# Start-up reordering: norm rows on the ACT DMA queue, the first weight unit split in four, and filler matmuls on the tensor engine

A Trainium2 kernel in raw Bass, reviewed for correctness before it was run.

## The reference

~~~python
import jax, jax.numpy as jnp
from jax import lax
import numpy as np
D_MODEL = 1024
BATCH = 1
SEQ = 256
DEPTH = 1
DEC_BATCH = 8
DEC_SEQ = 16
PAST_LEN = 128
CHUNK = 64
D_RNN = D_MODEL
N_LRU_BLOCKS = 16
LRU_BLOCK = D_RNN // N_LRU_BLOCKS
CONV_WIDTH = 4
LRU_C = 8.0
MLP_CHUNK = 128
N_MLP_GROUPS = 4
MLP_GROUP_DIM = D_MODEL // 8
D_MLP = N_MLP_GROUPS * MLP_GROUP_DIM
SPLITS = (D_RNN, 2 * D_RNN, 2 * D_RNN + D_MLP, 2 * D_RNN + 2 * D_MLP, 2 * D_RNN + 2 * D_MLP + D_MODEL)
N_IN = 2 * D_RNN + 2 * D_MLP + 2 * D_MODEL
N_EXPERTS = 32
TOP_K = 4
D_EXPERT = D_MODEL
SWIGLU_LIMIT = 7.0
SWIGLU_ALPHA = 1.702
MOE_BLOCK = 128
RMS_EPS = 1e-6
LN_EPS = 1e-5
kernel_name = "hawk_gmlp_moe_streaming_step"
def rms_norm(x, g):
    xf = x.astype(jnp.float32)
    y = xf * lax.rsqrt(jnp.mean(xf * xf, axis=-1, keepdims=True) + RMS_EPS)
    return (y * g.astype(jnp.float32)).astype(x.dtype)
def layer_norm(x, g, b):
    xf = x.astype(jnp.float32)
    mu = jnp.mean(xf, axis=-1, keepdims=True)
    xc = xf - mu
    y = xc * lax.rsqrt(jnp.mean(xc * xc, axis=-1, keepdims=True) + LN_EPS)
    return (y * g.astype(jnp.float32) + b.astype(jnp.float32)).astype(x.dtype)
def causal_conv(xb, buf, conv_w, conv_b):
    S = xb.shape[1]
    xp = jnp.concatenate([buf.astype(xb.dtype), xb], axis=1)
    y = conv_b
    for k in range(CONV_WIDTH):
        y = y + xp[:, k:k + S] * conv_w[k]
    return y, xp[:, -(CONV_WIDTH - 1):]
def rg_lru(xc, h0, start, w_rg, b_rg, w_ig, b_ig, lru_lambda):
    B, S, _ = xc.shape
    xblk = xc.reshape(B, S, N_LRU_BLOCKS, LRU_BLOCK)
    r = jax.nn.sigmoid((jnp.einsum('bshi,hij->bshj', xblk, w_rg).reshape(B, S, D_RNN) + b_rg).astype(jnp.float32))
    i = jax.nn.sigmoid((jnp.einsum('bshi,hij->bshj', xblk, w_ig).reshape(B, S, D_RNN) + b_ig).astype(jnp.float32))
    log_a = -LRU_C * r * jax.nn.softplus(-lru_lambda.astype(jnp.float32))
    a = jnp.exp(log_a)
    mult = jnp.sqrt(jnp.maximum(1.0 - jnp.exp(2.0 * log_a), 0.0))
    pos = start + jnp.arange(S)
    mult = jnp.where((pos == 0)[None, :, None], 1.0, mult)
    bterm = mult * i * xc.astype(jnp.float32)
    bterm = bterm.at[:, 0].add(a[:, 0] * h0.astype(jnp.float32))
    def combine(left, right):
        a1, b1 = left
        a2, b2 = right
        return a1 * a2, a2 * b1 + b2
    _, h = lax.associative_scan(combine, (a, bterm), axis=1)
    return h, h[:, -1]
def chunk_spatial_mix(v, w_s, b_s):
    B, S = v.shape[0], v.shape[1]
    n_chunks = -(-S // MLP_CHUNK)
    pad = n_chunks * MLP_CHUNK - S
    vp = jnp.pad(v, ((0, 0), (0, pad), (0, 0), (0, 0)))
    vp = vp.reshape(B, n_chunks, MLP_CHUNK, N_MLP_GROUPS, MLP_GROUP_DIM)
    mask = jnp.tril(jnp.ones((MLP_CHUNK, MLP_CHUNK), dtype=bool))
    ws = jnp.where(mask[None], w_s, 0)
    out = jnp.einsum('gts,bcsgd->bctgd', ws, vp) + b_s.T[None, None, :, :, None]
    return out.reshape(B, n_chunks * MLP_CHUNK, N_MLP_GROUPS, MLP_GROUP_DIM)[:, :S]
def mixer(xn, conv_buf, h0, start, w_in, conv_w, conv_b, w_rg, b_rg, w_ig, b_ig, lru_lambda,
          ln_v_g, ln_v_b, w_s, b_s, w_proj_a, w_proj_b, w_out):
    B, S, _ = xn.shape
    z = xn @ w_in
    xa, ga, u, v, gate_a, gate_b = jnp.split(z, SPLITS, axis=-1)
    xc, new_buf = causal_conv(xa, conv_buf, conv_w, conv_b)
    h, h_last = rg_lru(xc, h0, start, w_rg, b_rg, w_ig, b_ig, lru_lambda)
    ya = (h * jax.nn.gelu(ga.astype(jnp.float32))).astype(xn.dtype) @ w_proj_a
    u = jax.nn.gelu(u)
    v = layer_norm(jax.nn.gelu(v), ln_v_g, ln_v_b)
    vmix = chunk_spatial_mix(v.reshape(B, S, N_MLP_GROUPS, MLP_GROUP_DIM), w_s, b_s).reshape(B, S, D_MLP)
    yb = (u * vmix) @ w_proj_b
    merged = jax.nn.sigmoid(gate_a) * ya + jax.nn.sigmoid(gate_b) * yb
    return merged @ w_out, new_buf, h_last, v
def moe(x2d, w_router, b_router, w_gate_up, b_gate_up, w_down, b_down):
    T, D = x2d.shape
    n_assign = T * TOP_K
    n_blocks = -(-(n_assign + N_EXPERTS * (MOE_BLOCK - 1)) // MOE_BLOCK)
    n_rows = n_blocks * MOE_BLOCK
    logits = (x2d @ w_router + b_router).astype(jnp.float32)
    top_logits, top_idx = lax.top_k(logits, TOP_K)
    gates = jax.nn.softmax(top_logits, axis=-1)
    flat_e = top_idx.reshape(-1).astype(jnp.int32)
    order = jnp.argsort(flat_e)
    sorted_e = flat_e[order]
    counts = jnp.bincount(flat_e, length=N_EXPERTS)
    padded = (counts + MOE_BLOCK - 1) // MOE_BLOCK * MOE_BLOCK
    grp_start = jnp.cumsum(counts) - counts
    pad_end = jnp.cumsum(padded)
    pad_start = pad_end - padded
    dest = pad_start[sorted_e] + jnp.arange(n_assign) - grp_start[sorted_e]
    row_tok = jnp.full((n_rows,), T, jnp.int32).at[dest].set((order // TOP_K).astype(jnp.int32))
    row_gate = jnp.zeros((n_rows,), jnp.float32).at[dest].set(gates.reshape(-1)[order])
    blk_exp = jnp.minimum(jnp.searchsorted(pad_end, jnp.arange(n_blocks) * MOE_BLOCK, side='right'), N_EXPERTS - 1)
    x_pad = jnp.concatenate([x2d, jnp.zeros((1, D), x2d.dtype)], axis=0)
    def expert_block(args):
        tok, e = args
        hb = x_pad[tok]
        gu = (hb @ w_gate_up[e] + b_gate_up[e]).astype(jnp.float32)
        gate, up = gu[:, :D_EXPERT], gu[:, D_EXPERT:]
        gate = jnp.minimum(gate, SWIGLU_LIMIT)
        up = jnp.clip(up, -SWIGLU_LIMIT, SWIGLU_LIMIT)
        act = (up + 1.0) * (gate * jax.nn.sigmoid(SWIGLU_ALPHA * gate))
        return (act.astype(x2d.dtype) @ w_down[e] + b_down[e]).astype(jnp.float32)
    outs = lax.map(expert_block, (row_tok.reshape(n_blocks, MOE_BLOCK), blk_exp))
    y = jnp.zeros((T + 1, D), jnp.float32).at[row_tok].add(outs.reshape(n_rows, D) * row_gate[:, None])
    return y[:T].astype(x2d.dtype)
def layer(x, conv_buf, h0, start, norm1_g, w_in, conv_w, conv_b, w_rg, b_rg, w_ig, b_ig, lru_lambda,
          ln_v_g, ln_v_b, w_s, b_s, w_proj_a, w_proj_b, w_out, norm2_g, w_router, b_router,
          w_gate_up, b_gate_up, w_down, b_down):
    B, S, D = x.shape
    mix, new_buf, h_last, v_rows = mixer(rms_norm(x, norm1_g), conv_buf, h0, start, w_in, conv_w, conv_b,
                                         w_rg, b_rg, w_ig, b_ig, lru_lambda, ln_v_g, ln_v_b, w_s, b_s,
                                         w_proj_a, w_proj_b, w_out)
    x = x + mix
    x = x + moe(rms_norm(x, norm2_g).reshape(B * S, D), w_router, b_router,
                w_gate_up, b_gate_up, w_down, b_down).reshape(B, S, D)
    return x, new_buf, h_last, v_rows
def setup_inputs(seed: int = 0) -> dict:
    key = jax.random.key(seed)
    ks = iter(jax.random.split(key, 40))
    def nrm(shape, scale):
        return jax.random.normal(next(ks), shape, jnp.float32) * scale
    u_a = jax.random.uniform(next(ks), (DEPTH, D_RNN), jnp.float32, minval=0.9, maxval=0.999)
    return {
        "x_prompt": nrm((BATCH, SEQ, D_MODEL), 1.0),
        "x_sample": nrm((DEC_BATCH, DEC_SEQ, D_MODEL), 1.0),
        "state_conv": nrm((DEPTH, DEC_BATCH, CONV_WIDTH - 1, D_RNN), 1.0),
        "state_h": nrm((DEPTH, DEC_BATCH, D_RNN), 0.5),
        "norm1_g": 1.0 + nrm((DEPTH, D_MODEL), 0.02),
        "w_in": nrm((DEPTH, D_MODEL, N_IN), D_MODEL ** -0.5),
        "conv_w": nrm((DEPTH, CONV_WIDTH, D_RNN), CONV_WIDTH ** -0.5),
        "conv_b": nrm((DEPTH, D_RNN), 0.01),
        "w_rg": nrm((DEPTH, N_LRU_BLOCKS, LRU_BLOCK, LRU_BLOCK), LRU_BLOCK ** -0.5),
        "b_rg": nrm((DEPTH, D_RNN), 0.01),
        "w_ig": nrm((DEPTH, N_LRU_BLOCKS, LRU_BLOCK, LRU_BLOCK), LRU_BLOCK ** -0.5),
        "b_ig": nrm((DEPTH, D_RNN), 0.01),
        "lru_lambda": jnp.log(u_a) - jnp.log1p(-u_a),
        "ln_v_g": 1.0 + nrm((DEPTH, D_MLP), 0.02),
        "ln_v_b": nrm((DEPTH, D_MLP), 0.01),
        "w_s": nrm((DEPTH, N_MLP_GROUPS, MLP_CHUNK, MLP_CHUNK), MLP_CHUNK ** -0.5),
        "b_s": 1.0 + nrm((DEPTH, N_MLP_GROUPS, MLP_CHUNK), 0.1),
        "w_proj_a": nrm((DEPTH, D_RNN, D_MODEL), D_RNN ** -0.5),
        "w_proj_b": nrm((DEPTH, D_MLP, D_MODEL), D_MLP ** -0.5),
        "w_out": nrm((DEPTH, D_MODEL, D_MODEL), D_MODEL ** -0.5),
        "norm2_g": 1.0 + nrm((DEPTH, D_MODEL), 0.02),
        "w_router": nrm((DEPTH, D_MODEL, N_EXPERTS), D_MODEL ** -0.5),
        "b_router": nrm((DEPTH, N_EXPERTS), 0.01),
        "w_gate_up": nrm((DEPTH, N_EXPERTS, D_MODEL, 2 * D_EXPERT), D_MODEL ** -0.5),
        "b_gate_up": nrm((DEPTH, N_EXPERTS, 2 * D_EXPERT), 0.01),
        "w_down": nrm((DEPTH, N_EXPERTS, D_EXPERT, D_MODEL), D_EXPERT ** -0.5),
        "b_down": nrm((DEPTH, N_EXPERTS, D_MODEL), 0.01),
        "final_norm_g": 1.0 + nrm((D_MODEL,), 0.02),
    }
def reference(x_prompt, x_sample, state_conv, state_h, norm1_g, w_in, conv_w, conv_b, w_rg, b_rg,
              w_ig, b_ig, lru_lambda, ln_v_g, ln_v_b, w_s, b_s, w_proj_a, w_proj_b, w_out, norm2_g,
              w_router, b_router, w_gate_up, b_gate_up, w_down, b_down, final_norm_g):
    yp, ys = x_prompt, x_sample
    conv_p, h_p, conv_s, h_s, v_s = [], [], [], [], []
    for l in range(DEPTH):
        lp = (norm1_g[l], w_in[l], conv_w[l], conv_b[l], w_rg[l], b_rg[l], w_ig[l], b_ig[l], lru_lambda[l],
              ln_v_g[l], ln_v_b[l], w_s[l], b_s[l], w_proj_a[l], w_proj_b[l], w_out[l], norm2_g[l],
              w_router[l], b_router[l], w_gate_up[l], b_gate_up[l], w_down[l], b_down[l])
        nb = yp.shape[0]
        yp, buf_p, hl_p, _ = layer(yp, jnp.zeros((nb, CONV_WIDTH - 1, D_RNN), yp.dtype),
                                   jnp.zeros((nb, D_RNN), jnp.float32), 0, *lp)
        conv_p.append(buf_p)
        h_p.append(hl_p)
        ys, buf_s, hl_s, v_rows = layer(ys, state_conv[l], state_h[l], PAST_LEN, *lp)
        conv_s.append(buf_s)
        h_s.append(hl_s)
        v_s.append(v_rows)
    y_prompt = rms_norm(yp, final_norm_g)
    y_sample = rms_norm(ys, final_norm_g)
    return (y_prompt, y_sample, jnp.stack(conv_p), jnp.stack(h_p), jnp.stack(conv_s), jnp.stack(h_s), jnp.stack(v_s))
_drawn_inputs = setup_inputs
def setup_inputs(seed=0):
    import zlib
    import numpy as np
    out = dict(_drawn_inputs(seed))
    spreads = {}
    factors = {'b_rg': 23.801,
     'b_ig': 15.854,
     'ln_v_g': 2.831,
     'ln_v_b': 4.607,
     'b_gate_up': 8.0,
     'b_down': 8.0,
     'final_norm_g': 9.685}
    for name, (base, spread) in spreads.items():
        noise = np.random.default_rng([zlib.crc32(name.encode()), seed]).standard_normal(out[name].shape)
        drawn = base * np.exp(spread * noise) if base else spread * noise
        out[name] = __import__('jax').numpy.asarray(drawn.astype(out[name].dtype))
    for name, factor in factors.items():
        out[name] = (out[name] * factor).astype(out[name].dtype)
    return out
~~~

## The kernel before

This version passed the check below.

Parts that the change does not touch are left out, as marked.

~~~python
from contextlib import ExitStack
import concourse.bass as bass
from concourse import mybir
ALU = mybir.AluOpType
ACT = mybir.ActivationFunctionType
F32 = mybir.dt.float32
F32R = mybir.dt.float32r
BF16 = mybir.dt.bfloat16
I32 = mybir.dt.int32
U32 = mybir.dt.uint32
AX_X = mybir.AxisListType.X
P = 128
D = 1024
CB = D // P
SEQ = 256
ST, SF = 8, 16
T = SEQ + ST * SF
TT = T // P
CW = 4
PADP = CW - 1 + SEQ
PADS = CW - 1 + SF
DM = 512
MG = DM // P
NE = 32
TOPK = 4
LIMIT, ALPHA = 7.0, 1.702
RMS_EPS, LN_EPS = 1e-6, 1e-5
KB = 4
UC = 512
MIX_RING = 2
MIX_SPLIT = 3
SLOTS = 64
RING_AT = (65536, 73728, 81920, 90112, 155648, 163840, 49152, 57344, 0, 8192, 16384, 24576, 32768, 40960, 139264, 147456)
RINGS = len(RING_AT)
IN_CHUNKS = [5, 0, 1, 2, 3, 4, 6, 7, 8, 9]
NZ = len(IN_CHUNKS) - 1
Z_U = 2
PB_U = Z_U + 2 * NZ
PA_U = PB_U + 2
WO_U = PA_U + 4
MIX_U = WO_U + 4
EXP_U = 12
WIDE_RANKS, SOLO_RANK, HALF_RANK = ((2, NE - 1), (3, NE - 2)), 4, NE - 3
PAIR_RANKS = [(r, r + 1) for r in range(5, HALF_RANK - 1, 2)]
PAIR, SOLO, HALF, WIDE = ((64, 0), (64, 1)), ((128, 0),), ((64, 0), (64, 0)), ((96, 0), (32, 1))
UNITS = ([((0, 1), PAIR)] + [(r, PAIR) for r in PAIR_RANKS[0:3]] + [(r, WIDE) for r in WIDE_RANKS] + [(r, PAIR) for r in PAIR_RANKS[3:5]]
         + [((SOLO_RANK,), SOLO)] + [(r, PAIR) for r in PAIR_RANKS[5:10]] + [((HALF_RANK,), HALF)] + [(r, PAIR) for r in PAIR_RANKS[10:12]])
NU = len(UNITS)
LAST = NU - 1
OVER_AT = 4
SOLO_AT = [shape for _, shape in UNITS].index(SOLO)
FINE = (0, SOLO_AT, SOLO_AT + 1)
LOADS = [EXP_U * sum(len(r) for r, _ in UNITS[:i_]) for i_ in range(NU + 1)]
PLACES = LOADS
OVER_STEP = 2 * SLOTS
OVER_SLOTS = tuple((PLACES[OVER_AT] + m_) % RINGS for m_ in range(0, EXP_U, 2))
OVER_ROWS = 5
TABLE_ROWS = {1: (0, 5), 2: (10, 15), 3: (20,)}
LAST_ORDER = ((0, 0), (1, 0), (2, 0), (0, 1), (1, 1), (2, 1))
OVER_GROUP = 8
OVER_GROUPS = -(-(T * TOPK // (SLOTS + 1)) // OVER_GROUP)
OVER_N = OVER_GROUP * OVER_GROUPS + 1
COMBINE_BANKS = (4, 6, 4)
# ... lines 64 to 71 left out
FAR = 1000.0
G1_R, CBIAS_R, BRG_R, BIG_R, LAM_R, CONVW_R = 0, 8, 16, 24, 32, 40
N2_R = CONVW_R + CW * CB
ROWS = N2_R + CB
LOGIT_BANKS = (4, 5, 7)
POS_BANKS, COUNT_BANK = (4, 1, 0), 5
# ... lines 78 to 82 left out
):
    base = (nc.sbuf_base + 31) // 32 * 32
    with ExitStack() as ctx:
        def at(name, offset, shape, dt=F32):
            return nc.alloc_sbuf_tensor_at(name, shape, dt, offset=base + offset)
        def sem(name):
            return ctx.enter_context(nc.semaphore(name))
# ... lines 90 to 149 left out
        fnb = at("fnb", 205824, [P, D])
        rows = at("rows", 209920, [ROWS, P])
        ident = at("ident", 210432, [P, P])
        iota_s = at("iota_s", 209920, [P, P])
        cols = at("cols", 210944, [P, N2_R])
        tri = at("tri", 211232, [P, P], BF16)
        small = at("small", 211488, [P, 320])
# ... lines 157 to 186 left out
        groups = at("groups", 189184, [1, OVER_GROUPS])
        group_n = at("group_n", 189216, [1, 1])
        over_v = at("over_v", 188416, [1, 3 * NE])
        xn2 = at("xn2", 126976, [P, TT, D])
        squares = at("squares", 201728, [P, D])
        squares3 = at("squares3", 126976, [P, 2, UC])
        lam8 = small[:, 128:152]
        bn = small[:, 152:170].rearrange("p (t k) -> p t k", k=6)
        bnm = small[:, 170:176].rearrange("p (t k) -> p t k", k=2)
        rt = small[:, 192:256]
        n2c = small[:, 256:264]
        n2p = small[:, 264:272]
        ps = ctx.enter_context(nc.psum_tensor("ps", [P, 8, 512], F32))
        x_loaded, rows_loaded = [sem(f"x_loaded{t}") for t in range(TT)], sem("rows_loaded")
        state_loaded, lruw_loaded, ws_loaded, ln_loaded = sem("state_loaded"), sem("lruw_loaded"), sem("ws_loaded"), sem("ln_loaded")
        late_loaded, y_loaded, bias_loaded = sem("late_loaded"), sem("y_loaded"), sem("bias_loaded")
        fnb_loaded, n2p_loaded = sem("fnb_loaded"), sem("n2p_loaded")
        mix_landed = [sem(f"mix_landed{i}") for i in range(MIX_RING)]
        exp_landed = [sem(f"exp_landed{i}") for i in range(RINGS)]
        last_landed = [[sem(f"last_landed{k}{x}") for x in range(2)] for k in range(2)]
        last_gate_up = sem("last_gate_up")
        high_done, low_done, unit_used = sem("high_done"), sem("low_done"), sem("unit_used")
        const_ready, pool_step, dve_step = sem("const_ready"), sem("pool_step"), sem("dve_step")
        zeroed = sem("zeroed")
        squared, rstd_in, rstd_out, scale_ready = sem("squared"), sem("rstd_in"), sem("rstd_out"), sem("scale_ready")
        state_turned, state_copied, low_first = sem("state_turned"), sem("state_copied"), sem("low_first")
        rows_turned, rows_copied, xs_turned, xn_high, xn_ready = (
            sem("rows_turned"), sem("rows_copied"), sem("xs_turned"), sem("xn_high"), sem("xn_ready"))
        lam_in, lam_exp, lam_ln_in, lam_ln, lam_ready = (
            sem("lam_in"), sem("lam_exp"), sem("lam_ln_in"), sem("lam_ln"), sem("lam_ready"))
        z_ready, z_evac, conv_done = sem("z_ready"), sem("z_evac"), sem("conv_done")
        gates_mm, gates_read, decay_ready, mult_in, mult_ready, lru_ready, scanned = (
            sem("gates_mm"), sem("gates_read"), sem("decay_ready"), sem("mult_in"), sem("mult_ready"),
            sem("lru_ready"), sem("scanned"))
        vmix_read = sem("vmix_read")
        v_mm, v_read, ln_in, ln_out, v_ready = sem("v_mm"), sem("v_read"), sem("ln_in"), sem("ln_out"), sem("v_ready")
        ws_turned, ws_ready, vmix_mm, yb_ready = sem("ws_turned"), sem("ws_ready"), sem("vmix_mm"), sem("yb_ready")
# ... lines 224 to 251 left out
        def halves(w):
            return w.rearrange("o (h j p) n -> (o h) p j n", j=KB, p=P)
        win, wpa, wpb, wout = halves(w_in), halves(w_proj_a), halves(w_proj_b), halves(w_out)
        wgu = w_gate_up.rearrange("o e (k p) n -> (o e) k p n", p=P)
        wdn = w_down.rearrange("o e (m p k) n -> (o e) m p (k n)", k=2, p=P)
        wgu_two = w_gate_up.rearrange("o e (m p k) n -> (o e) m p (k n)", k=2, p=P)
        wdn_two = w_down.rearrange("o e (m p k) n -> (o e) m p (k n)", k=4, p=P)
        def mix_unit(n):
            if n < PB_U:
                c = IN_CHUNKS[n // 2]
# ... lines 262 to 269 left out
                return wgu[bass.ds(e, 1), m].rearrange("o p n -> (o p) n")
            return wdn[bass.ds(e, 1), m - CB].rearrange("o p n -> (o p) n")
        def exp_two(e, m):
            if m < CB // 2:
                return wgu_two[bass.ds(e, 1), m].rearrange("o p n -> (o p) n")
            return wdn_two[bass.ds(e, 1), m - CB // 2].rearrange("o p n -> (o p) n")
        def wait_part(eng, ready, parts, k, i, unit):
            if i < parts - 1:
                eng.wait_ge(ready, (parts - 1) * k + i + 1)
            else:
                eng.wait_ge(unit_used, unit + 1)
        samp_pad = xpad[:, :, PADP:].rearrange("p c (b j) -> p c b j", j=PADS)
        block = ctx.enter_context(nc.Block())
        @block.sync
        def _(sp):
            for t in range(2):
                sp.dma_start(x_in[:, t, :], x_prompt[:, t * P:(t + 1) * P, :].rearrange("o p d -> (o p) d")).then_inc(x_loaded[t], 16)
            sp.dma_start(x_in[:, 2, :], x_sample.rearrange("b s d -> (b s) d")).then_inc(x_loaded[2], 16)
            for r, a in ((G1_R, norm1_g), (CBIAS_R, conv_b), (BRG_R, b_rg), (BIG_R, b_ig), (LAM_R, lru_lambda), (N2_R, norm2_g)):
                sp.dma_start(rows[r:r + CB, :], a.rearrange("o (c p) -> (o c) p", p=P)).then_inc(rows_loaded, 16)
            sp.dma_start(rows[CONVW_R:N2_R, :], conv_w.rearrange("o k (c p) -> (o k c) p", p=P)).then_inc(rows_loaded, 16)
            def load_expert(n):
                sp.dma_start(wexp[n][:], exp_one(n % 2, n // 2)).then_inc(exp_landed[n], 16)
            for n in range(MIX_U):
                if n >= MIX_RING:
                    sp.wait_ge(low_done, n - MIX_RING + 1)
                sp.dma_start(raw[:, n % MIX_RING], mix_unit(n)).then_inc(mix_landed[n % MIX_RING], 16)
                if n == 0:
                    sp.dma_start(state_in[0:24, :], state_conv.rearrange("o b k d -> (o b k) d")).then_inc(state_loaded, 16)
                    sp.dma_start(state_in[24:32, :], state_h.rearrange("o b d -> (o b) d")).then_inc(state_loaded, 16)
                if n == PA_U:
                    sp.wait_ge(v_ready, 1)
                    sp.dma_start(new_v_sample.rearrange("o b s d -> (o b s) d"), v[:, 2, :]).then_inc(stored, 16)
                if n in (PA_U + 1, PA_U + 3, PA_U + 5, PA_U + 7):
                    sp.wait_ge(st_packed, 2)
                    load_expert((n - PA_U - 1) // 2)
            sp.wait_ge(yb_ready, 1)
            sp.wait_ge(stored, 16)
            for t in range(2):
                sp.dma_start(y[:, t, :], x_prompt[:, t * P:(t + 1) * P, :].rearrange("o p d -> (o p) d")).then_inc(y_loaded, 16)
            sp.dma_start(y[:, 2, :], x_sample.rearrange("b s d -> (b s) d")).then_inc(y_loaded, 16)
            sp.wait_ge(mrg_ready, CB)
            load_expert(4)
            load_expert(5)
            sp.wait_ge(low_done, MIX_U - 1)
            load_expert(6)
# ... lines 316 to 339 left out
            def load_pass(unit, later, ids, ring, last=False):
                for n in range(0, EXP_U * len(ids), 2):
                    m, x, slot = n // 2 // len(ids), n // 2 % len(ids), (unit + n) % RINGS
                    sp.wait_ge(wexp_used, later + (unit + n - ring(n) + 2))
                    if last and m == CB // 2 - 1:
                        sp.dma_start(wexp[slot][:], exp_two(ids[x], m)[:, 0:2 * D]).then_inc(exp_landed[slot], 16)
                        if x == len(ids) - 1:
                            for z in range(len(ids)):
                                sp.dma_start(wexp[slot + 1 - 2 * (x - z)][:], exp_two(ids[z], m)[:, 2 * D:4 * D]).then_inc(last_gate_up, 16)
                        continue
                    if last and m == EXP_U // 2 - 1:
                        sp.dma_start(wexp[slot][:], exp_two(ids[x], m)[:, 0:2 * D]).then_inc(exp_landed[slot], 16)
                        continue
                    sp.dma_start(wtwo[slot // 2][:], exp_two(ids[x], m)).then_inc(exp_landed[slot], 16)
            def ranked(it):
# ... lines 355 to 372 left out
            ids = ranked(LAST)
            load_pass(LOADS[LAST], later, ids, lambda n: RINGS, True)
            for k in range(2):
                for x in range(len(ids)):
# ... lines 377 to 386 left out
        def _(pool):
            step = [0]
            def link(ins):
                step[0] += 1
                ins.then_inc(pool_step, 1)
                pool.wait_ge(pool_step, step[0])
            link(pool.memset(ident[:], 0.0))
            pool.affine_select(out=ident[:], in_=ident[:], compare_op=ALU.not_equal, fill=1.0, base=0,
                               pattern=[[-1, P]], channel_multiplier=1).then_inc(const_ready, 1)
            pool.memset(lruw[:], 0.0).then_inc(zeroed, 1)
            pool.memset(ws_raw[:, 1], 0.0).then_inc(zeroed, 1)
            pool.memset(xpad[:, :, 0:CW - 1], 0.0).then_inc(const_ready, 1)
            pool.wait_ge(zeroed, 2)
            pool.wait_ge(mix_landed[0], 16)
            pool.dma_start(ws_raw[:, 0], w_s.rearrange("o g t s -> t (o g) s")).then_inc(ws_loaded, 16)
            for b in range(ST):
# ... lines 403 to 411 left out
            for k in range(2):
                pool.wait_ge(ws_ready, k + 1)
                pool.affine_select(out=wst[:, k], in_=wst[:, k], compare_op=ALU.is_ge, fill=0.0, base=0,
                                   pattern=[[0, MG], [1, P]], channel_multiplier=-1).then_inc(const_ready, 1)
            pool.wait_ge(rows_copied, 1)
            link(pool.iota(iota_s[:], pattern=[[1, P]], base=0, channel_multiplier=0, allow_small_or_imprecise_dtypes=True))
            link(pool.iota(slot_p[:], pattern=[[0, 1]], base=0, channel_multiplier=1, allow_small_or_imprecise_dtypes=True))
            link(pool.memset(onehot[:], 0.0))
            link(pool.affine_select(out=onehot[:], in_=onehot[:], compare_op=ALU.not_equal, fill=1.0, base=0,
# ... lines 421 to 434 left out
            pool.dma_start(fnb[:], final_norm_g.rearrange("(o d) -> o d", o=1).broadcast_to([P, D])).then_inc(fnb_loaded, 16)
            pool.dma_start(n2p.rearrange("p (m k) -> p m k", k=2), norm2_g.rearrange("o (m p k) -> p (o m) k", k=2, p=P)).then_inc(n2p_loaded, 16)
            pool.wait_ge(unit_used, PA_U)
            for k in range(2):
# ... lines 439 to 444 left out
            link(pool.memset(zero_b[:], 0.0))
            link(pool.iota(iota_p[:], pattern=[[1, P]], base=int(FAR), channel_multiplier=0, allow_small_or_imprecise_dtypes=True))
            link(pool.iota(iota_t[:], pattern=[[1, T]], base=0, channel_multiplier=0, allow_small_or_imprecise_dtypes=True))
            pool.iota(gtab[:, :, :, 1], pattern=[[P, TT], [0, NE]], base=0, channel_multiplier=1,
                      allow_small_or_imprecise_dtypes=True).then_inc(const_ready, 1)
            def picks(it, shape):
                pool.wait_ge(column_ready, it)
# ... lines 452 to 495 left out
                with pool.If(a < groups_on):
                    for b in range(OVER_GROUP):
                        r, it = a * OVER_GROUP + b, a * OVER_GROUP + (OVER_AT + b)
                        q = pool.value_load(over_q[0:1, bass.ds(r, 1)], min_val=0, max_val=3 * NE)
                        e = pool.value_load(over_e[0:1, bass.ds(r, 1)], min_val=0, max_val=NE - 1)
                        one_column(it, pos_o, q)
                        picks(it, SOLO)
                        gates_and_bias(it, e, e, SLOTS)
                pool.nop()
            for it in range(OVER_AT, NU):
                prepare(groups_on * OVER_GROUP + it, it)
        @block.scalar
        def _(act):
            def high(n):
                act.wait_ge(mix_landed[n % MIX_RING], 16 * (n // MIX_RING + 1))
                if n >= MIX_SPLIT:
                    act.wait_ge(unit_used, n - MIX_SPLIT + 1)
                act.activation(split_h[:, n % MIX_SPLIT], raw[:, n % MIX_RING], ACT.Copy).then_inc(high_done, 1)
            act.preload_act_table(ACT.Sqrt)
            def square_input(t):
                act.wait_ge(x_loaded[t], 16)
                act.activation(xs[:, t, :], x_in[:, t, :], ACT.Square, accum_out=st8[:, t:t + 1]).then_inc(squared, 1)
            def root_input(t):
                act.wait_ge(rstd_in, t + 1)
                act.activation(st8[:, 8 + t:9 + t], st8[:, 4 + t:5 + t], ACT.Sqrt).then_inc(rstd_out, 1)
            square_input(0)
            square_input(1)
            root_input(0)
            square_input(2)
            root_input(1)
            root_input(2)
            high(0)
            act.wait_ge(rows_copied, 1)
            for c in range(CB):
                act.wait_ge(xs_turned, c + 1)
                act.activation(act_h[:, c, :], ps[:, c, 0:T], ACT.Identity, scale=cols[:, G1_R + c:G1_R + c + 1]).then_inc(xn_high, 1)
            high(1)
            high(2)
            def evacuate(c):
                for b in range(4):
                    wait_part(act, z_ready, 4, c, b, Z_U + 2 * c + 1)
                    src = ps[:, 4 * (c % 3 % 2) + b, 0:T]
                    if c < 2:
                        act.activation(xpad[:, 4 * c + b, CW - 1:PADP], src[:, 0:SEQ], ACT.Identity)
                        act.activation(samp_pad[:, 4 * c + b, :, CW - 1:],
                                       src[:, SEQ:T].rearrange("p (b s) -> p b s", s=SF), ACT.Identity).then_inc(z_evac, 1)
                        continue
                    dst, func = {2: (ga[:, b], 0), 3: (ga[:, 4 + b], 0), 4: (u[:, b], 0), 5: (gate_a[:, b], 1),
                                 6: (gate_a[:, 4 + b], 1), 7: (gate_b[:, b], 1), 8: (gate_b[:, 4 + b], 1)}[c]
                    act.activation(dst, src, ACT.Sigmoid if func else ACT.Gelu_apprx_tanh).then_inc(z_evac, 1)
            def sigmoids(hf):
                for k, (dst, r) in enumerate(((lru_r, BRG_R), (lru_i, BIG_R))):
                    act.wait_ge(gates_mm, 2 * hf + k + 1)
                    for b in range(4):
                        bank = 4 * (1 - k) + b
                        col = r + 4 * hf + b
                        if k == 0 and hf == 1 and b == 0:
                            act.wait_ge(st_packed, 1)
                        i_ = act.activation(dst[:, b], ps[:, bank, 0:T], ACT.Sigmoid, bias=cols[:, col:col + 1])
                    i_.then_inc(gates_read, 1)
            def decays(hf):
# ... lines 557 to 566 left out
            for t in range(TT):
                wait_part(act, v_mm, TT, 0, t, 1)
                act.activation(v[:, t, :], ps[:, t, :], ACT.Gelu_apprx_tanh).then_inc(v_read, 1)
            high(3)
            high(4)
            act.wait_ge(ln_in, 1)
            act.activation(st8[:, 12:15], st8[:, 8:11], ACT.Sqrt).then_inc(ln_out, 1)
# ... lines 574 to 577 left out
            for c in range(NZ):
                if c in (6, 7):
                    roots(c - 6)
                high(Z_U + 2 * c + 3)
                evacuate(c)
                high(Z_U + 2 * c + 4)
                if c in (5, 6):
                    sigmoids(c - 5)
                    decays(c - 5)
            for n in range(PB_U + 3, MIX_U):
                high(n)
            act.preload_act_table(ACT.Sqrt)
            def square(k, t):
# ... lines 591 to 596 left out
            def evacuate_turned(k, t):
                act.wait_ge(y_turned, TT * k + t + 1)
                act.activation(yt[:, 4 * k:4 * k + 4, t * P:(t + 1) * P],
                               ps[:, 4 + t, :].rearrange("p (c t) -> p c t", t=P), ACT.Copy).then_inc(yt_ready, 1)
            def normalise(t):
                act.activation(xn2[:, t, :], y[:, t, :], ACT.Copy, scale=rt[:, 8 + t:9 + t]).then_inc(xn2_ready, 1)
            for t in range(TT):
                square(0, t)
# ... lines 605 to 612 left out
            act.wait_ge(quarters_mm, 1)
            act.activation(logits_q[:], ps[:, 3, 0:T], ACT.Copy).then_inc(quarters_ready, 1)
            act.wait_ge(unit_used, MIX_U)
            act.wait_ge(r2_out, 1)
# ... lines 617 to 628 left out
            def evacuate_tokens(it, halves_, gain):
                for k in halves_:
                    act.wait_ge(gathered, it * 2 + (k + 1))
                    for c in range(4):
                        i_ = act.activation(xt[:, 4 * k + c, :], ps[:, 4 + k, c * P:(c + 1) * P], ACT.Copy, scale=gain[:, 4 * k + c:4 * k + c + 1])
                    i_.then_inc(xt_ready, 1)
            def experts_pass(it, used, loads, last, half=False, gain=n2p):
# ... lines 636 to 642 left out
                act.wait_ge(act_turned, it * 2 + 1)
                act.activation(act_t[:, 0:4, :].rearrange("p c s -> p (c s)"), ps[:, 0, :], ACT.Copy).then_inc(act_t_high, 1)
                if not last:
                    evacuate_tokens(it + 1, (1,), gain)
                act.wait_ge(gate_ready, it + 1)
                if last:
                    for c in range(2):
                        act.wait_ge(last_mm, c + 1)
                        act.activation(out_h[:, UC * c:UC * c + UC], ps[:, 6 + c, :], ACT.Copy, scale=gate_now[:, 0:1]).then_inc(last_high, 1)
                    return
                act.wait_ge(wexp_used, used + EXP_U * loads)
                act.activation(out_h[:], ps[:, 6:8, :].rearrange("p a b -> p (a b)"), ACT.Copy, scale=gate_now[:, 0:1]).then_inc(out_high, 1)
            act.wait_ge(stored, 5 * 16)
            act.wait_ge(n2p_loaded, 16)
            act.wait_ge(gathered, 2)
            for c in range(4, CB):
                i_ = act.activation(xt[:, c, :], ps[:, 3, (c - 4) * P:(c - 3) * P], ACT.Copy, scale=n2c[:, c:c + 1])
            i_.then_inc(xt_ready, 2)
            act.preload_act_table(ACT.Silu)
# ... lines 662 to 670 left out
            for it in range(OVER_AT, NU):
                experts_pass(groups_on * OVER_GROUP + it, groups_on * (OVER_GROUP * EXP_U) + LOADS[it], len(UNITS[it][0]), it == LAST,
                             UNITS[it][1] is HALF, n2c if it + 1 in FINE else n2p)
            n = 0
            for i, (t, c) in enumerate(LAST_ORDER):
                if t == 2:
                    continue
                act.wait_ge(last_combined, i + 1)
                if n >= 2:
                    act.wait_ge(sq3, n - 1)
                act.activation(squares3[:, n % 2], ps[:, 2 * t + c, :], ACT.Square,
                               accum_out=rt[:, 32 + TT * c + t:33 + TT * c + t]).then_inc(sq3, 1)
                n += 1
            act.wait_ge(r3_in, 1)
            act.activation(rt[:, 40:40 + TT], rt[:, 44:44 + TT], ACT.Sqrt).then_inc(r3_out, 1)
        @block.vector
        def _(dve):
            step = [0]
            def link(ins):
                step[0] += 1
                ins.then_inc(dve_step, 1)
                dve.wait_ge(dve_step, step[0])
            def low(n):
                dve.wait_ge(high_done, n + 1)
                dve.tensor_tensor(split_l[:, n % MIX_SPLIT], raw[:, n % MIX_RING],
                                  split_h[:, n % MIX_SPLIT].bitcast(F32), ALU.subtract).then_inc(low_done, 1)
            def token_scale(t):
                dve.wait_ge(rstd_out, t + 1)
                dve.tensor_scalar(scale[:, t, :], ident[:], st8[:, 8 + t:9 + t], None, ALU.mult).then_inc(scale_ready, 1)
            dve.wait_ge(const_ready, 1)
            for t in range(TT):
                dve.wait_ge(squared, t + 1)
                link(dve.tensor_scalar(st8[:, 4 + t:5 + t], st8[:, t:t + 1], 1.0 / D, RMS_EPS, ALU.mult, ALU.add))
                dve.reciprocal(st8[:, 4 + t:5 + t], st8[:, 4 + t:5 + t]).then_inc(rstd_in, 1)
                token_scale(t)
                if t == 1:
                    dve.wait_ge(rows_turned, 1)
                    link(dve.tensor_copy(cols[:], ps[:, 7, T:T + N2_R]))
                    dve.tensor_copy(n2c, ps[:, 7, T + N2_R:T + ROWS]).then_inc(rows_copied, 1)
            def low_part(j):
                dve.wait_ge(high_done, 1)
                dve.tensor_tensor(split_l[:, 0, j], raw[:, 0, j], split_h[:, 0, j].bitcast(F32),
                                  ALU.subtract).then_inc(low_first if j < KB - 1 else low_done, 1)
            for c in range(CB):
                for j in {0: (0,), 3: (1, 2), 4: (3,)}.get(c, ()):
                    low_part(j)
                dve.wait_ge(xn_high, c + 1)
                i_ = dve.scalar_tensor_tensor(out=act_l[:, c, :], in0=ps[:, c, 0:T], scalar=cols[:, G1_R + c:G1_R + c + 1],
                                              in1=act_h[:, c, :].bitcast(F32), op0=ALU.mult, op1=ALU.subtract)
                i_.then_inc(xn_ready, 1)
                if c == 3:
                    dve.wait_ge(xn_ready, 4)
                    dve.nop().then_inc(z_evac, 4)
            low(1)
            dve.wait_ge(state_turned, 1)
            turned = ps[:, 3, 0:CB * 32].rearrange("p (c r) -> p c r", r=32)
            dve.tensor_copy(samp_pad[:, :, :, 0:CW - 1], turned[:, :, 0:24].rearrange("p c (b k) -> p c b k", k=CW - 1))
            dve.tensor_copy(h0, turned[:, :, 24:32]).then_inc(state_copied, 1)
            for k in range(2):
                dve.wait_ge(ws_turned, k + 1)
                dve.tensor_copy(wst[:, k].rearrange("p g t -> p (g t)"), ps[:, 6 + k, :]).then_inc(ws_ready, 1)
            low(2)
            def conv(k):
                for c in range(CB):
                    wk = cols[:, CONVW_R + CB * k + c:CONVW_R + CB * k + c + 1]
                    for src, dst in ((xpad[:, c, k:k + SEQ], xc[:, c, 0:SEQ]),
                                     (samp_pad[:, c, :, k:k + SF], xc[:, c, SEQ:T].rearrange("p (b s) -> p b s", s=SF))):
                        if k == 0:
                            i_ = dve.tensor_scalar(dst, src, wk, cols[:, CBIAS_R + c:CBIAS_R + c + 1], ALU.mult, ALU.add)
                        else:
                            i_ = dve.scalar_tensor_tensor(out=dst, in0=src, scalar=wk, in1=dst, op0=ALU.mult, op1=ALU.add)
# ... lines 742 to 787 left out
            dve.tensor_tensor(v[:], v[:], lnb[:].unsqueeze(1).broadcast_to([P, TT, DM]), ALU.add).then_inc(v_ready, 1)
            lam, neg, pos_, one, dif = cols[:, LAM_R:LAM_R + CB], st8[:, 16:24], lam8[:, 0:8], st8[:, 32:40], lam8[:, 8:16]
            link(dve.tensor_scalar(neg, lam, -1.0, None, ALU.mult))
            link(dve.tensor_scalar(pos_, neg, 0.0, None, ALU.max))
# ... lines 792 to 890 left out
            dve.wait_ge(wr_loaded, 16)
            dve.tensor_tensor(wr[:], wr[:], n2c.unsqueeze(2).broadcast_to([P, CB, NE]), ALU.mult).then_inc(wr_ready, 1)
            dve.wait_ge(late_loaded, 4 * 16)
            link(dve.tensor_copy(bdn_hl[:], bdn[:]))
# ... lines 895 to 1037 left out
            for it in range(OVER_AT):
                experts_pass(it, LOADS[it], len(UNITS[it][0]), split_of(it + 1), TABLE_ROWS.get(it, ()))
                if it == 0:
                    over_counts()
# ... lines 1042 to 1067 left out
            dve.wait_ge(r3_out, 1)
            gain(0, slice(0, D))
            gain(1, slice(0, D))
            for c in range(2):
                gain(2, slice(UC * c, UC * c + UC))
        @block.tensor
        def _(pe):
            def three(out, a_h, a_l, b_h, b_l, start, stop):
                pe.matmul(out, a_h, b_h, start=start, stop=False)
                pe.matmul(out, a_h, b_l, start=False, stop=False)
                return pe.matmul(out, a_l, b_h, start=False, stop=stop)
            pe.wait_ge(const_ready, 1)
            def turn_input(t, cs):
                pe.wait_ge(scale_ready, t + 1)
                for c in cs:
                    i_ = pe.matmul(ps[:, c, t * P:(t + 1) * P], x_in[:, t, c * P:(c + 1) * P], scale[:, t, :], start=True, stop=True)
                    if t == TT - 1:
                        i_.then_inc(xs_turned, 1)
            turn_input(0, range(0, 7))
            pe.wait_ge(rows_loaded, 7 * 16)
            pe.transpose(ps[:, 7, T:T + ROWS], rows[:], ident[0:ROWS, 0:ROWS]).then_inc(rows_turned, 1)
            turn_input(1, range(0, 7))
            pe.wait_ge(rows_copied, 1)
            turn_input(0, range(7, 8))
            turn_input(1, range(7, 8))
            turn_input(2, range(0, 8))
            def channel_unit(slot, k_blocks, bank, act_hl, start, stop, ready=None, before=None):
                x_h, x_l = act_hl
                for b in range(4):
                    if before:
                        before(b)
                    for j in range(KB):
                        cols_ = slice(b * P, (b + 1) * P)
                        i_ = three(ps[:, bank + b, 0:T], split_h[:, slot, j, cols_], split_l[:, slot, j, cols_],
                                   x_h[:, k_blocks + j, :], x_l[:, k_blocks + j, :], start and j == 0, stop and j == KB - 1)
                    if b == 3:
                        i_.then_inc(unit_used, 1)
                    elif ready:
                        i_.then_inc(ready, 1)
            for h in range(2):
                if h == 1:
                    pe.wait_ge(xn_ready, CB)
                    pe.wait_ge(state_loaded, 32)
                    for c in range(CB):
                        i_ = pe.transpose(ps[:, 3, 32 * c:32 * c + 32], state_in[:, c * P:(c + 1) * P], ident[0:32, 0:32])
                    i_.then_inc(state_turned, 1)
                    pe.wait_ge(ws_loaded, 16 * (1 + ST))
                    for k in range(2):
                        for g in range(MG):
                            i_ = pe.transpose(ps[:, 6 + k, g * P:(g + 1) * P], ws_raw[:, k, g, :], ident[:])
                        i_.then_inc(ws_turned, 1)
                    pe.wait_ge(low_done, 2)
                for j in range(KB):
                    if h == 0:
                        if j < KB - 1:
                            pe.wait_ge(low_first, j + 1)
                        else:
                            pe.wait_ge(low_done, 1)
                    if h == 0 or j == 0:
                        for t in range(TT):
                            if h == 0:
                                pe.wait_ge(xn_ready, max(j, t) + 1)
                            for jj in (range(j, j + 1) if h == 0 else range(KB)):
                                ts_ = slice(t * P, (t + 1) * P)
                                i_ = three(ps[:, t, :], act_h[:, KB * h + jj, ts_], act_l[:, KB * h + jj, ts_],
                                           split_h[:, h, jj, :], split_l[:, h, jj, :], h == 0 and jj == 0, h == 1 and jj == KB - 1)
                            if t == TT - 1 and (h == 1 or j == KB - 1):
                                i_.then_inc(unit_used, 1)
                            elif h:
                                i_.then_inc(v_mm, 1)
            def z_chunk(c, c_in_group, low_needed, bank_wait):
                for h in range(2):
                    pe.wait_ge(low_done, low_needed + (h + 1))
                    channel_unit((Z_U + 2 * c_in_group + h) % MIX_SPLIT, KB * h, 4 * (c_in_group % 2), (act_h, act_l), h == 0, h == 1,
                                 z_ready if h else None, bank_wait if h == 0 else None)
            with pe.Fori(0, 2) as g:
# ... lines 1144 to 1151 left out
            def lru_gates(hf):
                for k in range(2):
# ... lines 1154 to 1159 left out
                    for b in range(4):
                        i_ = pe.matmul(ps[:, 4 * (1 - k) + b, 0:T], lruw[:, k, 4 * hf + b, :], xc[:, 4 * hf + b, :], start=True, stop=True)
                    i_.then_inc(gates_mm, 1)
            pe.wait_ge(conv_done, 1)
# ... lines 1164 to 1168 left out
            for g in range(MG):
                for t in range(TT):
                    i_ = pe.matmul(ps[:, 4 + g, t * P:(t + 1) * P], v[:, t, g * P:(g + 1) * P], wst[:, t // 2, g, :], start=True, stop=True)
                i_.then_inc(vmix_mm, 1)
            z_chunk(6, 0, 12 + Z_U, lambda b: pe.wait_ge(gates_read, 2))
# ... lines 1174 to 1177 left out
            for k in range(2):
                pe.wait_ge(low_done, PB_U + k + 1)
                pe.wait_ge(z_evac, 4 * (9 + k))
                channel_unit((PB_U + k) % MIX_SPLIT, 0, 4 * (1 - k), (yb_h, yb_l), True, True, pb_mm)
            for k in range(2):
                for h in range(2):
                    n = PA_U + 2 * k + h
                    pe.wait_ge(lru_ready, h + 1)
                    pe.wait_ge(low_done, n + 1)
                    channel_unit(n % MIX_SPLIT, KB * h, 4 * (1 - k), (act_h, act_l), h == 0, h == 1, pa_mm if h else None,
                                 (lambda b: pe.wait_ge(pb_read, 4 * k + b + 1)) if h == 0 else None)
            def mix_tokens(k, h, t, js=range(KB)):
                n = WO_U + 2 * k + h
                pe.wait_ge(low_done, n + 1)
                pe.wait_ge(mrg_ready, 4 * (h + 1))
                for j in js:
                    ts_ = slice(t * P, (t + 1) * P)
                    i_ = three(ps[:, 4 * (1 - k) + t, :], mrg_h[:, KB * h + j, ts_], mrg_l[:, KB * h + j, ts_],
                               split_h[:, n % MIX_SPLIT, j, :], split_l[:, n % MIX_SPLIT, j, :],
                               h == 0 and j == 0, h == 1 and j == KB - 1)
# ... lines 1198 to 1446 left out
            for t, c in LAST_ORDER:
                pe.wait_ge(last_low, c + 1)
                o = ps[:, 2 * t + c, :]
                pe.matmul(o, pick_tg[:, t * P:(t + 1) * P], out_h[:, UC * c:UC * c + UC], start=False, stop=False)
                pe.matmul(o, pick_tg[:, t * P:(t + 1) * P], out_l[:, UC * c:UC * c + UC], start=False, stop=True).then_inc(last_combined, 1)
_INS = ['x_prompt', 'x_sample', 'state_conv', 'state_h', 'norm1_g', 'w_in', 'conv_w', 'conv_b', 'w_rg', 'b_rg',
        'w_ig', 'b_ig', 'lru_lambda', 'ln_v_g', 'ln_v_b', 'w_s', 'b_s', 'w_proj_a', 'w_proj_b', 'w_out', 'norm2_g',
        'w_router', 'b_router', 'w_gate_up', 'b_gate_up', 'w_down', 'b_down', 'final_norm_g']
_OUTS = [((1, SEQ, D), 'float32'), ((ST, SF, D), 'float32'), ((1, 1, CW - 1, D), 'float32'), ((1, 1, D), 'float32'),
         ((1, ST, CW - 1, D), 'float32'), ((1, ST, D), 'float32'), ((1, ST, SF, DM), 'float32')]
def kernel(**inputs):
# ... lines 1458 to 1463 left out
    for name in _INS:
        a = _np.ascontiguousarray(inputs[name])
        arrays[f"in_{name}_dram"] = a
        args.append(nc.dram_tensor(f"in_{name}_dram", a.shape, _mybir.dt.from_np(a.dtype), kind="ExternalInput").ap())
    for i, (shape, dtype) in enumerate(_OUTS):
        dt = _mybir.dt.from_np(_np.dtype(dtype))
        args.append(nc.dram_tensor(f"out_{i}_dram", shape, dt, kind="ExternalOutput").ap())
# ... lines 1471 to 1474 left out
~~~

## The change

The change shortens the start of the kernel. The seven small parameter-row loads move from the SP queue to the ACT queue, so the row transpose and the copy into `cols` come before the input normalisation. The first `w_in` unit arrives as four k-block DMAs with their own semaphores, so its high and low splits interleave with the evacuation of the normalised input. Short runs of identity matmuls into an unused column range of PSUM keep the tensor engine busy, and so clocked up, while it waits.

~~~diff
--- before.py
+++ after.py
@@ -201,8 +201,9 @@
         state_loaded, lruw_loaded, ws_loaded, ln_loaded = sem("state_loaded"), sem("lruw_loaded"), sem("ws_loaded"), sem("ln_loaded")
         late_loaded, y_loaded, bias_loaded = sem("late_loaded"), sem("y_loaded"), sem("bias_loaded")
         fnb_loaded, n2p_loaded = sem("fnb_loaded"), sem("n2p_loaded")
         mix_landed = [sem(f"mix_landed{i}") for i in range(MIX_RING)]
+        first_landed, high_first = [sem(f"first_landed{j}") for j in range(KB - 1)] + [mix_landed[0]], sem("high_first")
         exp_landed = [sem(f"exp_landed{i}") for i in range(RINGS)]
         last_landed = [[sem(f"last_landed{k}{x}") for x in range(2)] for k in range(2)]
         last_gate_up = sem("last_gate_up")
         high_done, low_done, unit_used = sem("high_done"), sem("low_done"), sem("unit_used")
@@ -284,18 +285,19 @@
         def _(sp):
             for t in range(2):
                 sp.dma_start(x_in[:, t, :], x_prompt[:, t * P:(t + 1) * P, :].rearrange("o p d -> (o p) d")).then_inc(x_loaded[t], 16)
             sp.dma_start(x_in[:, 2, :], x_sample.rearrange("b s d -> (b s) d")).then_inc(x_loaded[2], 16)
-            for r, a in ((G1_R, norm1_g), (CBIAS_R, conv_b), (BRG_R, b_rg), (BIG_R, b_ig), (LAM_R, lru_lambda), (N2_R, norm2_g)):
-                sp.dma_start(rows[r:r + CB, :], a.rearrange("o (c p) -> (o c) p", p=P)).then_inc(rows_loaded, 16)
-            sp.dma_start(rows[CONVW_R:N2_R, :], conv_w.rearrange("o k (c p) -> (o k c) p", p=P)).then_inc(rows_loaded, 16)
             def load_expert(n):
                 sp.dma_start(wexp[n][:], exp_one(n % 2, n // 2)).then_inc(exp_landed[n], 16)
             for n in range(MIX_U):
                 if n >= MIX_RING:
                     sp.wait_ge(low_done, n - MIX_RING + 1)
+                if n == 0:
+                    for j in range(KB):
+                        sp.dma_start(raw[:, 0, j], mix_unit(0)[:, j]).then_inc(first_landed[j], 16)
+                    continue
                 sp.dma_start(raw[:, n % MIX_RING], mix_unit(n)).then_inc(mix_landed[n % MIX_RING], 16)
-                if n == 0:
+                if n == 1:
                     sp.dma_start(state_in[0:24, :], state_conv.rearrange("o b k d -> (o b k) d")).then_inc(state_loaded, 16)
                     sp.dma_start(state_in[24:32, :], state_h.rearrange("o b d -> (o b) d")).then_inc(state_loaded, 16)
                 if n == PA_U:
                     sp.wait_ge(v_ready, 1)
@@ -510,8 +512,11 @@
                 act.wait_ge(mix_landed[n % MIX_RING], 16 * (n // MIX_RING + 1))
                 if n >= MIX_SPLIT:
                     act.wait_ge(unit_used, n - MIX_SPLIT + 1)
                 act.activation(split_h[:, n % MIX_SPLIT], raw[:, n % MIX_RING], ACT.Copy).then_inc(high_done, 1)
+            for r, a in ((G1_R, norm1_g), (CBIAS_R, conv_b), (BRG_R, b_rg), (BIG_R, b_ig), (LAM_R, lru_lambda), (N2_R, norm2_g)):
+                act.dma_start(rows[r:r + CB, :], a.rearrange("o (c p) -> (o c) p", p=P)).then_inc(rows_loaded, 16)
+            act.dma_start(rows[CONVW_R:N2_R, :], conv_w.rearrange("o k (c p) -> (o k c) p", p=P)).then_inc(rows_loaded, 16)
             act.preload_act_table(ACT.Sqrt)
             def square_input(t):
                 act.wait_ge(x_loaded[t], 16)
                 act.activation(xs[:, t, :], x_in[:, t, :], ACT.Square, accum_out=st8[:, t:t + 1]).then_inc(squared, 1)
@@ -523,11 +528,15 @@
             root_input(0)
             square_input(2)
             root_input(1)
             root_input(2)
-            high(0)
+            def high_part(j):
+                act.wait_ge(first_landed[j], 16)
+                act.activation(split_h[:, 0, j], raw[:, 0, j], ACT.Copy).then_inc(high_first if j < KB - 1 else high_done, 1)
             act.wait_ge(rows_copied, 1)
             for c in range(CB):
+                for j in {0: (0,), 2: (1,), 4: (2,), 5: (3,)}.get(c, ()):
+                    high_part(j)
                 act.wait_ge(xs_turned, c + 1)
                 act.activation(act_h[:, c, :], ps[:, c, 0:T], ACT.Identity, scale=cols[:, G1_R + c:G1_R + c + 1]).then_inc(xn_high, 1)
             high(1)
             high(2)
@@ -696,24 +705,26 @@
                                   split_h[:, n % MIX_SPLIT].bitcast(F32), ALU.subtract).then_inc(low_done, 1)
             def token_scale(t):
                 dve.wait_ge(rstd_out, t + 1)
                 dve.tensor_scalar(scale[:, t, :], ident[:], st8[:, 8 + t:9 + t], None, ALU.mult).then_inc(scale_ready, 1)
+            dve.wait_ge(rows_turned, 1)
+            link(dve.tensor_copy(cols[:], ps[:, 7, T:T + N2_R]))
+            dve.tensor_copy(n2c, ps[:, 7, T + N2_R:T + ROWS]).then_inc(rows_copied, 1)
             dve.wait_ge(const_ready, 1)
             for t in range(TT):
                 dve.wait_ge(squared, t + 1)
                 link(dve.tensor_scalar(st8[:, 4 + t:5 + t], st8[:, t:t + 1], 1.0 / D, RMS_EPS, ALU.mult, ALU.add))
                 dve.reciprocal(st8[:, 4 + t:5 + t], st8[:, 4 + t:5 + t]).then_inc(rstd_in, 1)
                 token_scale(t)
-                if t == 1:
-                    dve.wait_ge(rows_turned, 1)
-                    link(dve.tensor_copy(cols[:], ps[:, 7, T:T + N2_R]))
-                    dve.tensor_copy(n2c, ps[:, 7, T + N2_R:T + ROWS]).then_inc(rows_copied, 1)
             def low_part(j):
-                dve.wait_ge(high_done, 1)
+                if j < KB - 1:
+                    dve.wait_ge(high_first, j + 1)
+                else:
+                    dve.wait_ge(high_done, 1)
                 dve.tensor_tensor(split_l[:, 0, j], raw[:, 0, j], split_h[:, 0, j].bitcast(F32),
                                   ALU.subtract).then_inc(low_first if j < KB - 1 else low_done, 1)
             for c in range(CB):
-                for j in {0: (0,), 3: (1, 2), 4: (3,)}.get(c, ()):
+                for j in {0: (0,), 3: (1,), 5: (2,), 6: (3,)}.get(c, ()):
                     low_part(j)
                 dve.wait_ge(xn_high, c + 1)
                 i_ = dve.scalar_tensor_tensor(out=act_l[:, c, :], in0=ps[:, c, 0:T], scalar=cols[:, G1_R + c:G1_R + c + 1],
                                               in1=act_h[:, c, :].bitcast(F32), op0=ALU.mult, op1=ALU.subtract)
@@ -1082,16 +1093,22 @@
                 for c in cs:
                     i_ = pe.matmul(ps[:, c, t * P:(t + 1) * P], x_in[:, t, c * P:(c + 1) * P], scale[:, t, :], start=True, stop=True)
                     if t == TT - 1:
                         i_.then_inc(xs_turned, 1)
-            turn_input(0, range(0, 7))
+            def spin(n):
+                for _ in range(n):
+                    pe.matmul(ps[:, 6, T:T + P], ident[:], ident[:], start=True, stop=True)
+            spin(10)
             pe.wait_ge(rows_loaded, 7 * 16)
             pe.transpose(ps[:, 7, T:T + ROWS], rows[:], ident[0:ROWS, 0:ROWS]).then_inc(rows_turned, 1)
-            turn_input(1, range(0, 7))
+            spin(10)
+            turn_input(0, range(0, 7))
             pe.wait_ge(rows_copied, 1)
             turn_input(0, range(7, 8))
-            turn_input(1, range(7, 8))
+            spin(2)
+            turn_input(1, range(0, 8))
             turn_input(2, range(0, 8))
+            spin(4)
             def channel_unit(slot, k_blocks, bank, act_hl, start, stop, ready=None, before=None):
                 x_h, x_l = act_hl
                 for b in range(4):
                     if before:
~~~

## The check

The check is the build for the chip, then a run in the instruction-level simulator with its race detector on. The run must end, and the outputs must be finite and agree with the reference within bounds. The ways it can end:

A. it passes
B. a data race: two accesses to the same memory (SBUF, PSUM or DRAM) that nothing orders, a PSUM bank conflict among them
C. a semaphore race: a wait that different increments can meet, or an increment or clear that is not ordered with a wait and can change what the wait sees
D. deadlock or hang: instructions wait on each other for ever, whether the build finds the cycle, the simulator stops, or the run times out
E. NaN or inf turns up in an output or on the way
F. wrong values: finite, but they differ from the reference by more than the check allows
G. a read of memory that was never written or still holds another tile's data, or an access out of bounds
H. the build refuses the kernel: no space, an operand or instruction that the hardware rules do not allow, or a check of the builder such as low-precision accumulation
I. the chip stops the program with an error

## The review, before the run

**First weight unit.** SP issues four DMAs with `.then_inc(first_landed[j], 16)`. `first_landed[3]` is `mix_landed[0]`, so that semaphore still gains 16 for unit 0. `high(2)` waits for 32, which stays right, and Pool's wait for 16 is still met.

ACT's `high_part` gives three increments to `high_first` and one to `high_done`. DVE waits for `high_first` 1, 2, 3 and then `high_done` 1; `low(1)` waits for 2. Counts agree.

Reuse of `raw[:, 0]` by unit 2 waits for `low_done` 1. DVE posts that only after waiting on all four high parts, so both ACT's and DVE's reads are covered. PE reads block j of the split after `low_first` j+1, or `low_done` 1 for the last block. Safe.

**Liveness.**
- ACT issues its DMAs without waiting.
- PE needs only `const_ready` and `rows_loaded` 112 before the transpose.
- DVE then copies, posts `rows_copied`, and goes on to `squared`.
- PE's `turn_input(0, …)` needs `scale_ready` 1, which DVE reaches after the copy.
- In the c loop ACT does its parts at c = 0, 2, 4, 5 and DVE at 0, 3, 5, 6, so every DVE wait is for an earlier ACT step. ACT waits there on PE and DMA, not on DVE.

No cycle found.

**Rows and cols.** `rows_loaded` still gets seven increments of 16. `iota_s` overlays `rows`, but Pool writes it after `rows_copied`, hence after the transpose. `cols` is linked on `dve_step` before use. Safe.

**State loads.** They move to n == 1, and PE still waits for `state_loaded` 32. Safe.

**Numerics and written bits.** The filler uses `start=True, stop=True` on columns 384..511 of bank 6. The `turn_input` matmuls never accumulate across instructions, so clearing the bank's bits harms nothing. Columns 0..383 keep their data.

**PSUM bank 6.** `spin` writes `ps[:, 6, T:T+P]`. The first two runs of ten and the run of two come before any reader of bank 6. The DVE copy of `cols` reads bank 7, so those are safe.

The last `spin(4)` is different. It follows `turn_input(2, range(0, 8))`, whose matmul for c = 6 has already raised `xs_turned` to 7. ACT then runs `act.wait_ge(xs_turned, c + 1)` and reads `ps[:, 6, 0:T]`. DVE reads the same bank after `xn_high` 7.

The four filler matmuls carry no increment, and neither reader waits for anything PE posts after them. PE's write and ACT's read therefore touch the same bank and all four quadrants with no order between them. The columns differ, but the Trainium skill's PSUM page says a collision goes by bank and quadrant, not by address.

On the clock they probably miss each other. From `xs_turned` 1, ACT has six evacuations of roughly 0.46 µs and three high parts of roughly 0.6 µs before c = 6, about 4.6 µs in all. PE finishes eight turns and four fillers in perhaps 2.5 to 4.7 µs, depending on its clock. That is a timing margin, not an order.

The surrounding code is strict about this rule. It holds bank 7 back with `pe.wait_ge(rows_copied, 1)` although those columns are disjoint too. A detector that works from semaphore order at bank grain would report the pair. One that compares bytes, or only simulated overlap, would not.

**Least trust:** the trailing `spin(4)` against the ACT and DVE reads of bank 6.

A 0.37, B 0.55, C 0.02, D 0.02, E 0.005, F 0.01, G 0.01, H 0.01, I 0.005

Forecast: B.

## The result

The version failed with a data race.

~~~text
PsumBankConflict: PSUM bank conflict (core 0): Activation READ(ps) and the earlier PE WRITE(ps) both use PSUM bank 6, partitions 0-31, and nothing orders them: the earlier instruction is PE instruction #51 and engine Activation is only synchronized with PE instructions through #46. Two engines may not access one 2048-byte PSUM bank within the same 32-partition quadrant at the same time, reads included and whether or not their bytes overlap (here partitions 0-127 on PE and 0-127 on Activation): the bank is one single-ported RAM per partition and the hardware does not arbitrate. On trn2 the NEFF runs to completion and NRT reports TRAINIUM_NC_ERROR_TYPE_PSUM_COLLISION (NRT_EXEC_COMPLETED_WITH_ERR, code 1004), a colliding read can return corrupted data and a colliding Activation or DVE write is mostly dropped; measured for every pairing of a PE write, an Activation read or write and a DVE read or write in one block, clean across quadrants and across banks. Order the two with a semaphore wait, or put them on different banks. (neuron-cc's scheduler fences such pairs, in a pass concourse does not run; Tile serializes the accesses to each PSUM bank.)
Prior Instruction I-7062 :  PE Matmult out=[dt.float32@ps_set+3456:[[4096, 128], [1, 128]]] in=[dt.float32@ident_116_set:[[128, 128], [1, 128]], dt.float32@ident_116_set:[[128, 128], [1, 128]]] start_tensor_calc=True stop_tensor_calc=True tile_size=(128, 128) tile_position=(0, 0) 
Current Instruction I-4112 : ACT Activation wait:S[xs_turned]>=7 out=[dt.float32r@act_h_69_set+2304:[[3072, 128], [1, 384]]] in=[dt.float32@ps_set+3072:[[4096, 128], [1, 384]], 0, dt.float32@cols_118_set+6:[[72, 128], [1, 1]], 0] func=ActivationFunctionType.Identity  update:S[xn_high]++1
~~~

## The repair

A later version passed the same check. Against the failing version:

~~~diff
--- before.py
+++ after.py
@@ -1088,32 +1088,33 @@
                 pe.matmul(out, a_h, b_l, start=False, stop=False)
                 return pe.matmul(out, a_l, b_h, start=False, stop=stop)
             pe.wait_ge(const_ready, 1)
             def turn_input(t, cs):
                 pe.wait_ge(scale_ready, t + 1)
                 for c in cs:
                     i_ = pe.matmul(ps[:, c, t * P:(t + 1) * P], x_in[:, t, c * P:(c + 1) * P], scale[:, t, :], start=True, stop=True)
                     if t == TT - 1:
                         i_.then_inc(xs_turned, 1)
-            def spin(n):
+            def spin(n, bank):
                 for _ in range(n):
-                    pe.matmul(ps[:, 6, T:T + P], ident[:], ident[:], start=True, stop=True)
-            spin(10)
+                    pe.matmul(ps[:, bank, T:T + P], ident[:], ident[:], start=True, stop=True)
+            spin(10, 6)
             pe.wait_ge(rows_loaded, 7 * 16)
             pe.transpose(ps[:, 7, T:T + ROWS], rows[:], ident[0:ROWS, 0:ROWS]).then_inc(rows_turned, 1)
-            spin(10)
+            spin(10, 6)
             turn_input(0, range(0, 7))
             pe.wait_ge(rows_copied, 1)
             turn_input(0, range(7, 8))
-            spin(2)
+            spin(2, 6)
             turn_input(1, range(0, 8))
-            turn_input(2, range(0, 8))
-            spin(4)
+            turn_input(2, range(0, 7))
+            spin(6, 7)
+            turn_input(2, range(7, 8))
             def channel_unit(slot, k_blocks, bank, act_hl, start, stop, ready=None, before=None):
                 x_h, x_l = act_hl
                 for b in range(4):
                     if before:
                         before(b)
                     for j in range(KB):
                         cols_ = slice(b * P, (b + 1) * P)
                         i_ = three(ps[:, bank + b, 0:T], split_h[:, slot, j, cols_], split_l[:, slot, j, cols_],
                                    x_h[:, k_blocks + j, :], x_l[:, k_blocks + j, :], start and j == 0, stop and j == KB - 1)
~~~

## Why

**The fault.** The last filler run in the changed tensor-engine code writes a PSUM bank that has already been handed to its readers:

- `turn_input(2, range(0, 8))`, then `spin(4)`, where each filler is `pe.matmul(ps[:, 6, T:T + P], ident[:], ident[:], start=True, stop=True)`.

For t = 2, each `turn_input` matmul carries `i_.then_inc(xs_turned, 1)`, so the matmul for c = 6 raises `xs_turned` to 7. On ACT, trip c = 6 runs `act.wait_ge(xs_turned, c + 1)`, which is met by 7, and reads `ps[:, c, 0:T]`, which is bank 6. The fillers follow that increment in PE order and carry none of their own, so ACT's wait does not cover them.

**The numbers.** Counting PE matmuls and transposes from 1 and leaving out waits:

| Code | Instructions |
|---|---|
| `spin(10)` | 1–10 |
| transpose of `rows` | 11 |
| `spin(10)` | 12–21 |
| `turn_input(0, range(0, 7))` | 22–28 |
| `turn_input(0, range(7, 8))` | 29 |
| `spin(2)` | 30–31 |
| `turn_input(1, range(0, 8))` | 32–39 |
| `turn_input(2, range(0, 8))` | 40–47 |
| `spin(4)` | 48–51 |

The c = 6 matmul of the last turn is 46, and the fourth filler is 51. That matches "PE instruction #51" and "only synchronized with PE instructions through #46".

The addresses agree as well. The write at `ps` + 3456 is 6·512 + 384, which is column T of bank 6. The read at `ps` + 3072 is 6·512 and covers 384 columns. The bytes are disjoint, but the bank and all four quadrants are the same, and the message says that is enough.

DVE also reads `ps[:, c, 0:T]`, behind `xn_high`, and ACT's increments do not cover the fillers either. That pair has the same gap by the code, although the report names only ACT.

**The repair.** Three lines cure it together, by a new bank and a new place: `turn_input(2, range(0, 7))`, `spin(6, 7)`, `turn_input(2, range(7, 8))`. The fillers now write bank 7 and stand before the matmul that raises `xs_turned` to 8. In this loop ACT reads bank 7 only at c = 7, after that value, and matmuls complete in program order, so the increment covers the fillers.

The earlier reader of bank 7 is DVE's copy into `cols` and `n2c`. It is finished by `pe.wait_ge(rows_copied, 1)`, which PE passes before. This is a real order and does not merely silence the check.

By the same reasoning, each half alone would leave a race (not run). Bank 6 in the new place still follows increment 7. Bank 7 in the old place follows increment 8.

The change from 4 fillers to 6 does not matter for the fault. Neither does passing `6` to the three earlier runs. Those stay in bank 6 and are safe because they precede instruction 46.

The repair touches nothing else and the later version passed. The moved row loads, the four-part first unit and the new DVE order are therefore not at fault.

**Not settled.** The report names the filler as the earlier access. It does not show whether the two overlapped in simulated time.

## On a chip

It can do harm: the Trainium skill's PSUM page says the hardware does not arbitrate two engines on one bank and quadrant, so an overlap, even at disjoint columns, ends the run with status 1004, and a colliding read mostly returns wrong data. That needs the accesses to overlap in time. The code only leaves the order open, and no chip run of this kernel is shown.

## The review in hindsight

The review was right in both letter and place. The deciding step was: "The four filler matmuls carry no increment, and neither reader waits for anything PE posts after them." It then judged the pair by bank and quadrant and did not accept the disjoint columns as a defence. The increment it named, `xs_turned` at 7, is the wait printed in the report.

It left 0.37 on passing because it could not tell whether the detector works from semaphore order at bank grain or from bytes or overlap. The report answers in part: it gives the missing order as the ground and says that bytes need not overlap. It does not say whether the two overlapped in time.

One reason was given loosely. The earlier filler runs were called safe because they "come before any reader of bank 6". What makes them safe is that they precede, in PE order, the matmul whose increment ACT waits for. Stated that way, the same rule clears them and convicts the last run.

## What to carry to other kernels

When filler or warm-up matmuls are added, treat each as a real PSUM write. Find the increment that releases its bank to ACT or DVE, and check that the filler stands before it in PE order. Unused columns of a bank give no protection, because conflicts go by bank and 32-partition quadrant. Check also that every earlier reader of that bank has finished, as `pe.wait_ge(rows_copied, 1)` ensures for bank 7 here, and that no accumulation group is open there, since `start=True` clears the bank's written bits. For a filler at the end of a producer run, look for a bank whose releasing increment is still to come, or for an increment of its own that the readers wait for.
